# Hand-synchronised fp32r hi/lo kernel for one Fourier-mixing and squared-ReLU FFN block, with weights streamed through a four-slot ring

A Trainium2 kernel in raw Bass, reviewed for correctness before it was run.

## The reference

~~~python
import math
import jax
import jax.numpy as jnp
from jax import lax
import numpy as np
D_MODEL = 2048
BATCH = 1
SEQ = 512
DEPTH = 1
GRID_W = 64
CTX_LEN = 256
N_MIXERS = 4
NORM_EPS = 1e-6
D_FF = 4 * D_MODEL
N_ADA = 6
FNO_GROUPS = 4
GMLP_CHUNK = 128
GMLP_HEADS = 16
GMLP_WIDTH = D_MODEL
DIFF_HEADS = 8
DIFF_HEAD_DIM = D_MODEL // DIFF_HEADS // 2
DIFF_BLOCK_Q = 128
ROPE_THETA = 10000.0
GLA_HEADS = 4
GLA_DK = D_MODEL // 2
GLA_DV = D_MODEL
GLA_DK_HEAD = GLA_DK // GLA_HEADS
GLA_DV_HEAD = GLA_DV // GLA_HEADS
GLA_GATE_RANK = 16
GLA_TAU = 16.0
GLA_CHUNK = 64
GLA_IN = 2 * GLA_DK + 2 * GLA_DV + 2 * GLA_GATE_RANK
kernel_name = 'hybrid_interleaved_fourier_gmlp_diffattn_gla_dit'
def _layer_count(kind):
    return len(range(kind, DEPTH, N_MIXERS))
def _rmsnorm(x, g, eps=NORM_EPS):
    xf = x.astype(jnp.float32)
    y = xf * lax.rsqrt(jnp.mean(xf * xf, axis=-1, keepdims=True) + eps)
    return (y * g.astype(jnp.float32)).astype(x.dtype)
def _layernorm(x, g, b, eps=1e-5):
    xf = x.astype(jnp.float32)
    mu = jnp.mean(xf, axis=-1, keepdims=True)
    xc = xf - mu
    var = jnp.mean(xc * xc, axis=-1, keepdims=True)
    return (xc * lax.rsqrt(var + eps) * g.astype(jnp.float32) + b.astype(jnp.float32)).astype(x.dtype)
def _modulate(x, g, shift, scale):
    return _rmsnorm(x, g) * (1 + scale) + shift
def _sq_relu_mlp(h, w_in, w_out):
    return jnp.square(jax.nn.relu(h @ w_in)) @ w_out
def fourier_mix(h, w_out):
    b, n, d = h.shape
    hg = h.astype(jnp.float32).reshape(b, n, FNO_GROUPS, d // FNO_GROUPS)
    f = jnp.fft.fftn(hg, axes=(1, 3), norm='ortho').real
    return f.reshape(b, n, d).astype(h.dtype) @ w_out
def chunk_gmlp(h, w_in, ln_g, ln_b, w_s, b_s, w_out):
    b, n, _ = h.shape
    z = jax.nn.gelu(h @ w_in, approximate=False)
    u, v = jnp.split(z, 2, axis=-1)
    v = _layernorm(v, ln_g, ln_b)
    vc = v.reshape(b, n // GMLP_CHUNK, GMLP_CHUNK, GMLP_HEADS, GMLP_WIDTH // GMLP_HEADS)
    s = jnp.einsum('hpq,bcqhe->bcphe', w_s, vc) + b_s.T[:, :, None]
    return (u * s.reshape(b, n, GMLP_WIDTH)) @ w_out
def _axial_rope(n, head_dim):
    rows = n // GRID_W
    row = jnp.broadcast_to(jnp.arange(rows)[:, None], (rows, GRID_W)).reshape(-1).astype(jnp.float32)
    col = jnp.broadcast_to(jnp.arange(GRID_W)[None, :], (rows, GRID_W)).reshape(-1).astype(jnp.float32)
    n_freq = head_dim // 4
    inv = ROPE_THETA ** (-jnp.arange(n_freq, dtype=jnp.float32) / n_freq)
    ang = jnp.concatenate([row[:, None] * inv, col[:, None] * inv], axis=-1)
    return jnp.cos(ang), jnp.sin(ang)
def _apply_rope(x, cos, sin):
    x1, x2 = jnp.split(x, 2, axis=-1)
    cos = cos.astype(x.dtype)
    sin = sin.astype(x.dtype)
    return jnp.concatenate([x1 * cos - x2 * sin, x1 * sin + x2 * cos], axis=-1)
def diff_attention(hx, hc, w_in, lam_vecs, subln_g, w_out, lam_init):
    b, n, d = hx.shape
    nh, hd = DIFF_HEADS, DIFF_HEAD_DIM
    def qkv(h):
        l = h.shape[1]
        q, k, v = jnp.split(h @ w_in, 3, axis=-1)
        q = q.reshape(b, l, nh, 2, hd).transpose(0, 2, 3, 1, 4)
        k = k.reshape(b, l, nh, 2, hd).transpose(0, 2, 3, 1, 4)
        v = v.reshape(b, l, nh, 2 * hd).transpose(0, 2, 1, 3)
        return q, k, v
    qx, kx, vx = qkv(hx)
    qc, kc, vc = qkv(hc)
    cos, sin = _axial_rope(n, hd)
    qx = _apply_rope(qx, cos, sin)
    kx = _apply_rope(kx, cos, sin)
    lam = (jnp.exp(jnp.sum(lam_vecs[0].astype(jnp.float32) * lam_vecs[1].astype(jnp.float32)))
           - jnp.exp(jnp.sum(lam_vecs[2].astype(jnp.float32) * lam_vecs[3].astype(jnp.float32)))
           + lam_init)
    scale = hd ** -0.5
    def attend(q, k, v):
        s = jnp.einsum('bhcqd,bhckd->bhcqk', q, k, preferred_element_type=jnp.float32) * scale
        p = jax.nn.softmax(s, axis=-1)
        a = p[:, :, 0] - lam * p[:, :, 1]
        return jnp.einsum('bhqk,bhkv->bhqv', a.astype(v.dtype), v)
    oc = attend(qc, kc, vc)
    k_all = jnp.concatenate([kx, kc], axis=3)
    v_all = jnp.concatenate([vx, vc], axis=2)
    nb = n // DIFF_BLOCK_Q
    q_blocks = jnp.moveaxis(qx.reshape(b, nh, 2, nb, DIFF_BLOCK_Q, hd), 3, 0)
    ox = lax.map(lambda qb: attend(qb, k_all, v_all), q_blocks)
    ox = jnp.moveaxis(ox, 0, 2).reshape(b, nh, n, 2 * hd)
    def finish(o):
        o = _rmsnorm(o, subln_g) * (1 - lam_init)
        return o.transpose(0, 2, 1, 3).reshape(b, o.shape[2], d) @ w_out
    return finish(ox), finish(oc)
def _gla_scan(q, k, v, g, s0):
    b, nh, l, _ = q.shape
    nc = l // GLA_CHUNK
    mask = jnp.tril(jnp.ones((GLA_CHUNK, GLA_CHUNK), dtype=bool))
    def to_chunks(t):
        return jnp.moveaxis(t.reshape(b, nh, nc, GLA_CHUNK, t.shape[-1]), 2, 0)
    def step(s, inp):
        qc, kc, vc, gc = inp
        bcum = jnp.cumsum(gc, axis=-2)
        blast = bcum[..., -1:, :]
        q_dec = qc * jnp.exp(bcum)
        k_inv = kc * jnp.exp(-bcum)
        k_tail = kc * jnp.exp(blast - bcum)
        att = jnp.where(mask, jnp.einsum('bhtd,bhsd->bhts', q_dec, k_inv), 0.0)
        o = jnp.einsum('bhtd,bhdv->bhtv', q_dec, s) + jnp.einsum('bhts,bhsv->bhtv', att, vc)
        s_new = jnp.exp(blast)[..., 0, :, None] * s + jnp.einsum('bhsd,bhsv->bhdv', k_tail, vc)
        return s_new, o
    s_final, o = lax.scan(step, s0, (to_chunks(q), to_chunks(k), to_chunks(v), to_chunks(g)))
    return jnp.moveaxis(o, 0, 2).reshape(b, nh, l, v.shape[-1]), s_final
def _gla_final_state(k, v, g):
    bcum = jnp.cumsum(g, axis=2)
    return jnp.einsum('bhsd,bhsv->bhdv', k * jnp.exp(bcum[:, :, -1:] - bcum), v)
def gla_mix(hx, hc, w_in, w_gate_up, b_gate, norm_g, w_out, need_ctx_out):
    b = hx.shape[0]
    splits = [GLA_DK, 2 * GLA_DK, 2 * GLA_DK + GLA_DV, 2 * GLA_DK + 2 * GLA_DV,
              2 * GLA_DK + 2 * GLA_DV + GLA_GATE_RANK]
    def project(h):
        l = h.shape[1]
        def heads(t, e):
            return t.reshape(b, l, GLA_HEADS, e).transpose(0, 2, 1, 3).astype(jnp.float32)
        q, k, v, r, gd_f, gd_b = jnp.split(h @ w_in, splits, axis=-1)
        def log_gate(gd, j):
            z = (gd @ w_gate_up[j] + b_gate[j]).astype(jnp.float32)
            return heads(jax.nn.log_sigmoid(z) / GLA_TAU, GLA_DK_HEAD)
        q = heads(q, GLA_DK_HEAD) * (GLA_DK_HEAD ** -0.5)
        return q, heads(k, GLA_DK_HEAD), heads(v, GLA_DV_HEAD), r, log_gate(gd_f, 0), log_gate(gd_b, 1)
    def flip(t):
        return jnp.flip(t, axis=2)
    def finish(o, r):
        o = _rmsnorm(o.astype(r.dtype), norm_g)
        l = o.shape[2]
        o = o.transpose(0, 2, 1, 3).reshape(b, l, GLA_DV)
        return (o * jax.nn.silu(r)) @ w_out
    qx, kx, vx, rx, gfx, gbx = project(hx)
    qc, kc, vc, rc, gfc, gbc = project(hc)
    zeros = jnp.zeros((b, GLA_HEADS, GLA_DK_HEAD, GLA_DV_HEAD), jnp.float32)
    if need_ctx_out:
        oc_f, sc_f = _gla_scan(qc, kc, vc, gfc, zeros)
        oc_b, sc_b = _gla_scan(flip(qc), flip(kc), flip(vc), flip(gbc), zeros)
        oc = finish(oc_f + flip(oc_b), rc)
    else:
        sc_f = _gla_final_state(kc, vc, gfc)
        sc_b = _gla_final_state(flip(kc), flip(vc), flip(gbc))
        oc = None
    ox_f, _ = _gla_scan(qx, kx, vx, gfx, sc_f)
    ox_b, _ = _gla_scan(flip(qx), flip(kx), flip(vx), flip(gbx), sc_b)
    return finish(ox_f + flip(ox_b), rx), oc
def setup_inputs(seed: int = 0) -> dict:
    key = jax.random.key(seed)
    keys = iter(jax.random.split(key, 32))
    f32 = jnp.float32
    d = D_MODEL
    def nrm(shape, scale):
        return jax.random.normal(next(keys), shape, f32) * scale
    def gain(shape):
        return 1.0 + 0.05 * jax.random.normal(next(keys), shape, f32)
    n_a, n_b, n_c, n_d = (_layer_count(m) for m in range(N_MIXERS))
    return {
        'x': nrm((BATCH, SEQ, d), 1.0),
        'c': nrm((BATCH, d), 1.0),
        'ctx': nrm((BATCH, CTX_LEN, d), 1.0),
        'c_ctx': nrm((d,), 1.0),
        'w_ada': nrm((DEPTH, d, N_ADA * d), 0.5 * d ** -0.5),
        'b_ada': nrm((DEPTH, N_ADA * d), 0.02),
        'g_norm_mix': gain((DEPTH, d)),
        'g_norm_ffn': gain((DEPTH, d)),
        'w_ffn_in': nrm((DEPTH, d, D_FF), d ** -0.5),
        'w_ffn_out': nrm((DEPTH, D_FF, d), D_FF ** -0.5),
        'g_final': gain((d,)),
        'fno_w_out': nrm((n_a, d, d), d ** -0.5),
        'gmlp_w_in': nrm((n_b, d, 2 * GMLP_WIDTH), d ** -0.5),
        'gmlp_ln_g': gain((n_b, GMLP_WIDTH)),
        'gmlp_ln_b': nrm((n_b, GMLP_WIDTH), 0.02),
        'gmlp_w_s': nrm((n_b, GMLP_HEADS, GMLP_CHUNK, GMLP_CHUNK), GMLP_CHUNK ** -0.5),
        'gmlp_b_s': gain((n_b, GMLP_HEADS, GMLP_CHUNK)),
        'gmlp_w_out': nrm((n_b, GMLP_WIDTH, d), GMLP_WIDTH ** -0.5),
        'diff_w_in': nrm((n_c, d, 3 * d), d ** -0.5),
        'diff_lambda': nrm((n_c, 4, DIFF_HEAD_DIM), 0.1),
        'diff_subln_g': gain((n_c, 2 * DIFF_HEAD_DIM)),
        'diff_w_out': nrm((n_c, d, d), d ** -0.5),
        'gla_w_in': nrm((n_d, d, GLA_IN), d ** -0.5),
        'gla_w_gate_up': nrm((n_d, 2, GLA_GATE_RANK, GLA_DK), GLA_GATE_RANK ** -0.5),
        'gla_b_gate': nrm((n_d, 2, GLA_DK), 0.1),
        'gla_norm_g': gain((n_d, GLA_DV_HEAD)),
        'gla_w_out': nrm((n_d, GLA_DV, d), GLA_DV ** -0.5),
    }
def reference(x, c, ctx, c_ctx, w_ada, b_ada, g_norm_mix, g_norm_ffn, w_ffn_in, w_ffn_out, g_final,
              fno_w_out, gmlp_w_in, gmlp_ln_g, gmlp_ln_b, gmlp_w_s, gmlp_b_s, gmlp_w_out,
              diff_w_in, diff_lambda, diff_subln_g, diff_w_out,
              gla_w_in, gla_w_gate_up, gla_b_gate, gla_norm_g, gla_w_out):
    silu_c = jax.nn.silu(c)
    silu_cc = jax.nn.silu(c_ctx)
    for i in range(DEPTH):
        kind, j = i % N_MIXERS, i // N_MIXERS
        last = i == DEPTH - 1
        mod_x = (silu_c @ w_ada[i] + b_ada[i])[:, None, :]
        mod_c = silu_cc @ w_ada[i] + b_ada[i]
        sh1, sc1, ga1, sh2, sc2, ga2 = jnp.split(mod_x, N_ADA, axis=-1)
        ch1, cs1, cg1, ch2, cs2, cg2 = jnp.split(mod_c, N_ADA, axis=-1)
        hx = _modulate(x, g_norm_mix[i], sh1, sc1)
        hc = _modulate(ctx, g_norm_mix[i], ch1, cs1)
        if kind == 0:
            ox, oc = fourier_mix(hx, fno_w_out[j]), fourier_mix(hc, fno_w_out[j])
        elif kind == 1:
            gp = (gmlp_w_in[j], gmlp_ln_g[j], gmlp_ln_b[j], gmlp_w_s[j], gmlp_b_s[j], gmlp_w_out[j])
            ox, oc = chunk_gmlp(hx, *gp), chunk_gmlp(hc, *gp)
        elif kind == 2:
            lam_init = 0.8 - 0.6 * math.exp(-0.3 * i)
            ox, oc = diff_attention(hx, hc, diff_w_in[j], diff_lambda[j], diff_subln_g[j],
                                    diff_w_out[j], lam_init)
        else:
            ox, oc = gla_mix(hx, hc, gla_w_in[j], gla_w_gate_up[j], gla_b_gate[j], gla_norm_g[j],
                             gla_w_out[j], not last)
        x = x + ga1 * ox
        x = x + ga2 * _sq_relu_mlp(_modulate(x, g_norm_ffn[i], sh2, sc2), w_ffn_in[i], w_ffn_out[i])
        if not last:
            ctx = ctx + cg1 * oc
            ctx = ctx + cg2 * _sq_relu_mlp(_modulate(ctx, g_norm_ffn[i], ch2, cs2), w_ffn_in[i], w_ffn_out[i])
    return _rmsnorm(x, g_final)
_drawn_inputs = setup_inputs
def setup_inputs(seed=0):
    import zlib
    import numpy as np
    out = dict(_drawn_inputs(seed))
    spreads = {}
    factors = {'g_norm_mix': 4.867, 'g_norm_ffn': 3.326}
    for name, (base, spread) in spreads.items():
        noise = np.random.default_rng([zlib.crc32(name.encode()), seed]).standard_normal(out[name].shape)
        drawn = base * np.exp(spread * noise) if base else spread * noise
        out[name] = jnp.asarray(drawn.astype(out[name].dtype))
    for name, factor in factors.items():
        out[name] = (out[name] * factor).astype(out[name].dtype)
    return out
~~~

## The kernel

A first version; none has passed the check yet.

The kernel computes the whole DiT block on one core. The adaLN vectors are built on VectorE as running multiply-adds and finished by ones-matmuls; the token and channel DFTs, the mixing matmul and the FFN run as three fp32r matmuls over hi/lo splits to keep near-fp32 accuracy. All weights pass through a four-slot `raw` ring loaded by the sync queue, and those of mix, up and down also through a two-slot split buffer `wsp`. SBUF regions and all eight PSUM banks are reused by phase, and the last seven FFN chunks run in a per-engine loop with semaphore targets computed from the trip number.

~~~python
import math
from contextlib import ExitStack
import numpy as np
import concourse.bass as bass
from concourse import mybir
def fourier_ffn_block(nc, x, c, w_ada, vectors, bias_rows, g_final, w_mix, w_ffn_in, w_ffn_out,
                      seq_table, chan_table, identity, out):
    F32, F32R = mybir.dt.float32, mybir.dt.float32r
    ALU, ACT = mybir.AluOpType, mybir.ActivationFunctionType
    P = 128
    N, D = x.shape
    FF = w_ffn_in.shape[1]
    TT = N // P
    DT = D // P
    GROUPS = 4
    GD = D // GROUPS
    GT = GD // P
    HALF = N // 2
    COLS = 512
    UK = 4
    UNIT = UK * COLS
    DB = D // COLS
    CH = 1024
    CHUNKS = FF // CH
    HT = CH // P
    RAW = 4
    WS = 2
    EPS = 1e-6
    NORM = 1.0 / math.sqrt(N * GD)
    assert N == GD == COLS and D == UNIT
    SHIFT1, SCALE1, GATE1, SHIFT2, SCALE2, GATE2 = range(6)
    units = [("seq", i) for i in range(2)]
    units += [("ada", SCALE1, k) for k in range(DT)]
    units += [("chan", i) for i in range(4)]
    units += [("ada", SHIFT1, k) for k in range(DT)]
    units += [("ada", GATE1, k) for k in range(DT)]
    second = [("ada", SHIFT2, k) for k in range(DT)] + [("ada", SCALE2, k) for k in range(DT)]
    mix_units = [(d, q) for d in range(DB) for q in range(DT // UK)]
    per_mix = len(second) // len(mix_units)
    for i, (d, q) in enumerate(mix_units):
        units += [("mix", d, q)] + second[per_mix * i:per_mix * (i + 1)]
    HB = CH // COLS
    up_units = [("up", g, q) for g in range(HB) for q in range(DT // UK)]
    down_units = [("down", 0, 0), ("down", 1, 0), ("down", 0, 1), ("down", 1, 1),
                  ("down", 2, 0), ("down", 2, 1), ("down", 3, 0), ("down", 3, 1)]
    chunk_units = up_units + down_units
    UP_END = [1 + max(j for j, w in enumerate(chunk_units) if w[:2] == ("up", g)) for g in range(HB)]
    DOWN_END = [1 + max(j for j, w in enumerate(chunk_units) if w[:2] == ("down", d)) for d in range(DB)]
    MODS1 = 5
    MODS_READY = MODS1 + DT + 3
    per_up = DT // len(up_units)
    FIRST_CHUNK = len(units)
    for i, w in enumerate(up_units):
        units += [w] + [("ada", GATE2, k) for k in range(per_up * i, per_up * (i + 1))]
    units += down_units
    LATER = len(units)
    CU = len(chunk_units)
    assert CU % RAW == 0 and CU % WS == 0 and len(mix_units) % WS == 0
    MU = len(mix_units)
    ada_order = [w for w in units if w[0] == "ada"]
    weight_order = [w for w in units if w[0] in ("mix", "up", "down")]
    position = {w: u for u, w in enumerate(units[:FIRST_CHUNK])}
    position.update({("c0",) + w if w[0] in ("up", "down") else w: FIRST_CHUNK + i
                     for i, w in enumerate(units[FIRST_CHUNK:])})
    def unit_at(chunk, j):
        if isinstance(chunk, int) and chunk == 0:
            return position[("c0",) + chunk_units[j]]
        return (chunk - 1) * CU + (LATER + j)
    def slot_of(chunk, j):
        return unit_at(0, j) % RAW if isinstance(chunk, int) and chunk == 0 else (LATER + j) % RAW
    def uses_of(chunk, j):
        if isinstance(chunk, int) and chunk == 0:
            return unit_at(0, j) // RAW
        return (chunk - 1) * (CU // RAW) + (LATER + j) // RAW
    ada_v = w_ada.rearrange("(k p) n -> p k n", p=P)
    mix_v = w_mix.rearrange("(k p) n -> p k n", p=P)
    up_v = w_ffn_in.rearrange("(k p) n -> p k n", p=P)
    down_v = w_ffn_out.rearrange("(k p) n -> p k n", p=P)
    with ExitStack() as ctx:
        top = [nc.sbuf_base + (-nc.sbuf_base) % 32]
        def region(words):
            at = top[0]
            top[0] += (4 * words + 31) // 32 * 32
            assert top[0] <= nc.sbuf_usable_end
            return at
        def place(name, shape, dt, at, skip=0):
            return nc.alloc_sbuf_tensor_at(name, shape, dt, offset=at + 4 * skip)
        at_x, at_acts, at_hid, at_w = (region(TT * D), region(2 * DT * N), region(2 * HT * N),
                                       region(2 * WS * UNIT))
        at_raw, at_gate, at_acc, at_tmp = region(RAW * UNIT), region(D), region(D), region(D)
        xres = place("xres", [P, TT, D], F32, at_x)
        acts = place("acts", [P, DT, 2, N], F32R, at_acts)
        spec = place("spec", [P, DT, N], F32, at_acts, skip=DT * N)
        hid = place("hid", [P, HT, 2, N], F32R, at_hid)
        seqt = place("seqt", [P, 2, TT, N], F32R, at_hid)
        modp = place("modp", [P, 2, 2, GT, N], F32R, at_hid)
        acc_b = place("acc_b", [P, D], F32, at_hid, skip=2 * HT * N - D)
        normed = place("normed", [P, TT, D], F32, at_hid)
        wsp = place("wsp", [P, WS, 2, UK, COLS], F32R, at_w)
        xsp = place("xsp", [P, 2, 2, TT, GD], F32R, at_w)
        chant = place("chant", [P, 4, GT, GD], F32R, at_w)
        raw = place("raw", [P, RAW, UNIT], F32, at_raw)
        gate = place("gate", [P, D], F32, at_gate)
        acc_a = place("acc_a", [P, D], F32, at_acc)
        gfin = place("gfin", [P, D], F32, at_acc)
        junk = place("junk", [P, D], F32, at_tmp)
        relu = place("relu", [P, 2, COLS], F32, at_tmp)
        square = place("square", [P, 2, COLS], F32, at_tmp, skip=2 * COLS)
        gated = place("gated", [P, TT, COLS], F32, at_tmp)
        four = place("four", [P, 2, N], F32, at_tmp)
        odd = place("odd", [P, 2, HALF], F32, at_tmp, skip=2 * N)
        hmod = place("hmod", [P, 2, N], F32, at_tmp)
        def small(name, shape):
            words = int(np.prod(shape[1:]))
            return place(name, shape, F32, region(words))
        ident = small("ident", [P, P])
        ones = small("ones", [P, P])
        vecs = small("vecs", [P, P])
        vec_t = small("vec_t", [P, P])
        c_rows = small("c_rows", [DT, P])
        c_exp = small("c_exp", [P, DT])
        c_den = small("c_den", [P, DT])
        c_t = small("c_t", [P, DT])
        silu = small("silu", [P, DT])
        mods = small("mods", [P, 6, DT])
        ssq = small("ssq", [P, 3, TT])
        rms = small("rms", [P, 3, TT])
        mean = small("mean", [P, 3, TT])
        inv = small("inv", [P, 3, TT])
        brow = gate[0:1, :]
        banks = ctx.enter_context(nc.psum_tensor("banks", [P, 8, COLS], F32))
        def sem(name):
            return ctx.enter_context(nc.semaphore(name))
        const_in = sem("const_in")
        brow_in = sem("brow_in")
        x_in = [sem(f"x_in{t}") for t in range(TT)]
        raw_full = [sem(f"raw_full{s}") for s in range(RAW)]
        ones_set = sem("ones_set")
        turned = sem("turned")
        vec_ready = sem("vec_ready")
        exp_done = sem("exp_done")
        silu_step = sem("silu_step")
        silu_ready = sem("silu_ready")
        sq_done = sem("sq_done")
        mean_done = sem("mean_done")
        rms_done = sem("rms_done")
        inv_done = sem("inv_done")
        xhi_done, xlo_done = sem("xhi_done"), sem("xlo_done")
        table_ready = sem("table_ready")
        spec_sum, spec_done = sem("spec_sum"), sem("spec_done")
        gemv_step = sem("gemv_step")
        col_sum = sem("col_sum")
        mod_step = sem("mod_step")
        spec_mod = sem("spec_mod")
        modp_hi, modp_lo = sem("modp_hi"), sem("modp_lo")
        chan_sum = sem("chan_sum")
        odd_zero, odd_done = sem("odd_zero"), sem("odd_done")
        four_done, four_hi, four_lo = sem("four_done"), sem("four_hi"), sem("four_lo")
        gate_ready = sem("gate_ready")
        w_hi, w_lo, w_used = sem("w_hi"), sem("w_lo"), sem("w_used")
        y_read = sem("y_read")
        x_updated = sem("x_updated")
        norm_done = sem("norm_done")
        h2_turned = sem("h2_turned")
        hmod_done, h2_hi, h2_lo = sem("hmod_done"), sem("h2_hi"), sem("h2_lo")
        h_relu, h_square, h_hi, h_lo = sem("h_relu"), sem("h_square"), sem("h_hi"), sem("h_lo")
        gfin_in = sem("gfin_in")
        y_normed = sem("y_normed")
        stored = sem("stored")
        HALVES = 2 * HB
        Y1 = DB
        block = ctx.enter_context(nc.Block())
        @block.sync
        def _(sp):
            def unit_source(w, chunk):
                if w[0] == "seq":
                    return seq_table[w[1]].rearrange("(t p) n -> p t n", p=P)
                if w[0] == "chan":
                    return chan_table[w[1]].rearrange("(t p) n -> p t n", p=P)
                if w[0] == "ada":
                    return ada_v[:, w[2], w[1] * D:(w[1] + 1) * D]
                if w[0] == "mix":
                    return mix_v[:, UK * w[2]:UK * (w[2] + 1), COLS * w[1]:COLS * (w[1] + 1)]
                if w[0] == "up":
                    return up_v[:, UK * w[2]:UK * (w[2] + 1),
                                bass.ds(chunk * CH + COLS * w[1], COLS)]
                return down_v[:, bass.ds(chunk * HT + UK * w[2], UK), COLS * w[1]:COLS * (w[1] + 1)]
            def consumed(w):
                if w[0] == "ada":
                    return gemv_step, ada_order.index(w) + 1
                if w[0] in ("seq", "chan"):
                    return table_ready, (0 if w[0] == "seq" else 2) + w[1] + 1
                return w_lo, weight_order.index(w) + 1
            def load(w, slot, chunk=0):
                src = unit_source(w, chunk)
                dst = raw[:, slot, :]
                if len(src.shape) == 3:
                    dst = dst.rearrange("p (a n) -> p a n", a=src.shape[1])
                sp.dma_start(dst, src).then_inc(raw_full[slot], 16)
            for t in range(TT):
                sp.dma_start(xres[:, t, :], x[t * P:(t + 1) * P, :]).then_inc(x_in[t], 16)
            for u, w in enumerate(units):
                if u >= RAW:
                    sp.wait_ge(*consumed(units[u - RAW]))
                load(w, u % RAW)
            with sp.Fori(1, CHUNKS) as chunk:
                for j, w in enumerate(chunk_units):
                    sp.wait_ge(w_lo, chunk * CU + (MU + j - RAW + 1))
                    load(w, slot_of(chunk, j), chunk)
        @block.gpsimd
        def _(pool):
            pool.dma_start(brow, bias_rows[0:1, :]).then_inc(brow_in, 16)
            pool.wait_ge(x_updated, DB)
            pool.dma_start(brow, bias_rows[1:2, :]).then_inc(brow_in, 16)
            pool.wait_ge(col_sum, 6)
            pool.dma_start(gfin[:, :], g_final.to_broadcast([P, D])).then_inc(gfin_in, 16)
        @block.scalar
        def _(act):
            act.dma_start(ident[:, :], identity).then_inc(const_in, 16)
            act.dma_start(vecs[:, :], vectors).then_inc(const_in, 16)
            act.dma_start(c_rows[:, :], c).then_inc(const_in, 16)
            act.wait_ge(vec_ready, 1)
            nc.scalar.activation(c_exp[:, :], c_t[:, :], ACT.Exp, scale=-1.0).then_inc(exp_done, 1)
            def root(stage):
                act.wait_ge(mean_done, stage + 1)
                nc.scalar.activation(rms[:, stage, :], mean[:, stage, :], ACT.Sqrt).then_inc(rms_done, 1)
            for t in range(TT):
                act.wait_ge(x_in[t], 16)
                if t >= 1:
                    act.wait_ge(sq_done, t)
                nc.scalar.activation(junk[:, :], xres[:, t, :], ACT.Square,
                                     accum_out=ssq[:, 0, t:t + 1]).then_inc(sq_done, 1)
            root(0)
            act.wait_ge(inv_done, 1)
            def evacuate_spec(d):
                act.wait_ge(spec_sum, d + 1)
                nc.scalar.activation(spec[:, d, :], banks[:, d % 4, :], ACT.Copy).then_inc(spec_done, 1)
            for q in range(GROUPS):
                if q >= 2:
                    act.wait_ge(spec_sum, GT * (q - 1))
                for t in range(TT):
                    nc.scalar.activation(xsp[:, q % 2, 0, t, :], xres[:, t, q * GD:(q + 1) * GD], ACT.Copy,
                                         scale=inv[:, 0, t:t + 1]).then_inc(xhi_done, 1)
                if q >= 1:
                    for d in range(GT * (q - 1), GT * q):
                        evacuate_spec(d)
            for d in range(GT * (GROUPS - 1), DT):
                evacuate_spec(d)
            def spec_high(g):
                act.wait_ge(spec_mod, g + 1)
                if g >= 2:
                    act.wait_ge(chan_sum, GT * (g - 1))
                nc.scalar.activation(modp[:, g % 2, 0, :, :], spec[:, GT * g:GT * (g + 1), :],
                                     ACT.Copy).then_inc(modp_hi, 1)
            spec_high(0)
            spec_high(1)
            for k in range(DT):
                act.wait_ge(chan_sum, k + 1)
                if k == 0:
                    act.wait_ge(odd_zero, 1)
                if k >= 2:
                    act.wait_ge(four_done, k - 1)
                nc.scalar.activation(odd[:, k % 2, 1:HALF], banks[:, 2 * (k % 2) + 1, 1:HALF],
                                     ACT.Copy).then_inc(odd_done, 1)
                act.wait_ge(four_done, k + 1)
                nc.scalar.activation(acts[:, k, 0, :], four[:, k % 2, :], ACT.Copy).then_inc(four_hi, 1)
                if k % GT == GT - 1 and k // GT + 2 < GROUPS:
                    spec_high(k // GT + 2)
            def weight_high(n, slot, uses, ws, used):
                act.wait_ge(raw_full[slot], (uses + 1) * 16)
                if used is not None:
                    act.wait_ge(w_used, used)
                nc.scalar.activation(wsp[:, ws, 0, :, :], raw[:, slot, :].rearrange("p (a n) -> p a n", a=UK),
                                     ACT.Copy).then_inc(w_hi, 1)
            act.wait_ge(chan_sum, DT)
            for n, w in enumerate(mix_units):
                u = position[("mix",) + w]
                weight_high(n, u % RAW, u // RAW, n % WS, n - WS + 1 if n >= WS else None)
                if n == 1:
                    act.wait_ge(col_sum, 3)
                    nc.scalar.activation(gate[:, :].rearrange("p (a n) -> p a n", a=DB),
                                         banks[:, 4:8, :], ACT.Copy).then_inc(gate_ready, 1)
            def chunk_high(chunk, j):
                weight_high(None, slot_of(chunk, j), uses_of(chunk, j), j % WS, MU + CU * chunk + j - WS + 1)
            chunk_high(0, 0)
            chunk_high(0, 1)
            for t in range(TT):
                act.wait_ge(x_updated, DB)
                act.wait_ge(sq_done, TT + t)
                nc.scalar.activation(junk[:, :], xres[:, t, :], ACT.Square,
                                     accum_out=ssq[:, 1, t:t + 1]).then_inc(sq_done, 1)
            root(1)
            act.wait_ge(mod_step, MODS_READY)
            for k in range(DT):
                act.wait_ge(h2_turned, k + 1)
                if k >= 2:
                    act.wait_ge(h2_lo, k - 1)
                nc.scalar.activation(hmod[:, k % 2, :], banks[:, 4 + k % 4, :], ACT.Identity,
                                     scale=mods[:, SCALE2, k:k + 1],
                                     bias=mods[:, SHIFT2, k:k + 1]).then_inc(hmod_done, 1)
                act.wait_ge(hmod_done, k + 1)
                nc.scalar.activation(acts[:, k, 0, :], hmod[:, k % 2, :], ACT.Copy).then_inc(h2_hi, 1)
            def hidden_relu(chunk, g, half):
                h = HALVES * chunk + 2 * g + half
                act.wait_ge(w_used, CU * chunk + (MU + UP_END[g]))
                if half == 0 and g == 0:
                    act.wait_ge(x_updated, Y1 + DB * chunk)
                if half == 0:
                    act.wait_ge(h2_lo, DT)
                if not isinstance(h, int) or h >= 1:
                    act.wait_ge(h_square, h)
                b = 4 * (g % 2) + 2 * half
                nc.scalar.activation(relu[:, :, :], banks[:, b:b + 2, :], ACT.Relu).then_inc(h_relu, 1)
            def hidden_high(chunk, g, half):
                h = HALVES * chunk + 2 * g + half
                act.wait_ge(h_square, h + 1)
                t = 4 * g + 2 * half
                nc.scalar.activation(hid[:, t:t + 2, 0, :], square[:, :, :], ACT.Copy).then_inc(h_hi, 1)
            def chunk_body(chunk):
                for j in range(CU):
                    if not (isinstance(chunk, int) and chunk == 0 and j < 2):
                        if j == DT // UK + 1 or j == 2 * (DT // UK) + 1:
                            if j == 2 * (DT // UK) + 1 and isinstance(chunk, int) and chunk == 0:
                                act.wait_ge(col_sum, 6)
                                nc.scalar.activation(gate[:, :].rearrange("p (a n) -> p a n", a=DB),
                                                     banks[:, 0:4, :], ACT.Copy).then_inc(gate_ready, 1)
                            hidden_relu(chunk, j // (DT // UK) - 1, 0)
                        chunk_high(chunk, j)
                        if j == DT // UK + 1 or j == 2 * (DT // UK) + 1:
                            g = j // (DT // UK) - 1
                            hidden_relu(chunk, g, 1)
                            hidden_high(chunk, g, 0)
                            hidden_high(chunk, g, 1)
            chunk_body(0)
            with act.Fori(1, CHUNKS) as chunk:
                chunk_body(chunk)
            for t in range(TT):
                act.wait_ge(x_updated, Y1 + DB * CHUNKS)
                act.wait_ge(sq_done, 2 * TT + t)
                nc.scalar.activation(junk[:, :], xres[:, t, :], ACT.Square,
                                     accum_out=ssq[:, 2, t:t + 1]).then_inc(sq_done, 1)
            root(2)
            for t in range(TT):
                act.wait_ge(y_normed, t + 1)
                act.dma_start(out[t * P:(t + 1) * P, :], xres[:, t, :]).then_inc(stored, 16)
            act.wait_ge(stored, 16 * TT)
        @block.vector
        def _(dve):
            nc.vector.memset(ones[:, :], 1.0).then_inc(ones_set, 1)
            dve.wait_ge(turned, 1)
            nc.vector.tensor_copy(c_t[:, :], banks[:, 1, 0:DT]).then_inc(vec_ready, 1)
            nc.vector.tensor_copy(vec_t[:, :], banks[:, 0, 0:P]).then_inc(vec_ready, 1)
            dve.wait_ge(exp_done, 1)
            nc.vector.tensor_scalar(c_den[:, :], c_exp[:, :], 1.0, None, ALU.add).then_inc(silu_step, 1)
            dve.wait_ge(silu_step, 1)
            nc.vector.reciprocal(c_exp[:, :], c_den[:, :]).then_inc(silu_step, 1)
            dve.wait_ge(silu_step, 2)
            nc.vector.tensor_tensor(silu[:, :], c_t[:, :], c_exp[:, :], ALU.mult).then_inc(silu_ready, 1)
            def inverse(stage):
                dve.wait_ge(sq_done, (stage + 1) * TT)
                nc.vector.tensor_scalar(mean[:, stage, :], ssq[:, stage, :], 1.0 / D, EPS,
                                        ALU.mult, ALU.add).then_inc(mean_done, 1)
                dve.wait_ge(rms_done, stage + 1)
                nc.vector.reciprocal(inv[:, stage, :], rms[:, stage, :]).then_inc(inv_done, 1)
                dve.wait_ge(inv_done, stage + 1)
            steps = [0]
            def gemv(j, k):
                u = position[("ada", j, k)]
                s = u % RAW
                acc = acc_a if j in (SCALE1, GATE1, SHIFT2, GATE2) else acc_b
                if steps[0] == 0:
                    dve.wait_ge(silu_ready, 1)
                if k == 0 and j in (GATE1, SHIFT2, GATE2):
                    dve.wait_ge(col_sum, {GATE1: 1, SHIFT2: 3, GATE2: 4}[j])
                if k == 0 and j == SCALE2:
                    dve.wait_ge(chan_sum, DT)
                dve.wait_ge(raw_full[s], (u // RAW + 1) * 16)
                if k == 0:
                    ins = nc.vector.tensor_scalar(acc[:, :], raw[:, s, :], silu[:, 0:1], None, ALU.mult)
                else:
                    dve.wait_ge(gemv_step, steps[0])
                    ins = nc.vector.scalar_tensor_tensor(acc[:, :], raw[:, s, :], silu[:, k:k + 1], acc[:, :],
                                                         ALU.mult, ALU.add)
                ins.then_inc(gemv_step, 1)
                steps[0] += 1
            def table(dst, w):
                u = position[w]
                dve.wait_ge(raw_full[u % RAW], (u // RAW + 1) * 16)
                nc.vector.tensor_copy(dst, raw[:, u % RAW, :].rearrange("p (a n) -> p a n", a=UK))\
                    .then_inc(table_ready, 1)
            def x_low(q):
                for t in range(TT):
                    dve.wait_ge(xhi_done, TT * q + t + 1)
                    nc.vector.scalar_tensor_tensor(
                        xsp[:, q % 2, 1, t, :], xres[:, t, q * GD:(q + 1) * GD], inv[:, 0, t:t + 1],
                        xsp[:, q % 2, 0, t, :].bitcast(F32), ALU.mult, ALU.subtract).then_inc(xlo_done, 1)
            for i in range(2):
                table(seqt[:, i, :, :], ("seq", i))
            gemv(SCALE1, 0)
            inverse(0)
            for q in range(GROUPS):
                x_low(q)
                for k in range(1 + 4 * q, min(5 + 4 * q, DT)):
                    gemv(SCALE1, k)
            dve.wait_ge(spec_sum, DT)
            for i in range(4):
                table(chant[:, i, :, :], ("chan", i))
            for k in range(DT):
                gemv(SHIFT1, k)
            def add_bias(j, bank, col):
                nc.vector.tensor_tensor(mods[:, j, :], banks[:, bank, col:col + DT],
                                        vec_t[:, j * DT:(j + 1) * DT], ALU.add).then_inc(mod_step, 1)
            def times_gain(j, gain):
                nc.vector.scalar_tensor_tensor(mods[:, j, :], mods[:, j, :], 1.0, gain, ALU.add,
                                               ALU.mult).then_inc(mod_step, 1)
            dve.wait_ge(col_sum, 2)
            dve.wait_ge(vec_ready, 2)
            add_bias(SCALE1, 4, 0)
            add_bias(SHIFT1, 5, 0)
            dve.wait_ge(mod_step, 2)
            times_gain(SCALE1, vec_t[:, 6 * DT:7 * DT])
            dve.wait_ge(mod_step, 3)
            nc.vector.tensor_scalar(mods[:, SCALE1, :], mods[:, SCALE1, :], NORM, None, ALU.mult)\
                .then_inc(mod_step, 1)
            nc.vector.tensor_scalar(mods[:, SHIFT1, :], mods[:, SHIFT1, :], N * NORM, None, ALU.mult)\
                .then_inc(mod_step, 1)
            dve.wait_ge(mod_step, MODS1)
            dve.wait_ge(spec_done, DT)
            nc.vector.memset(odd[:, :, 0:1], 0.0).then_inc(odd_zero, 1)
            scaled = [0]
            def modulate(g):
                for d in range(GT * g, GT * (g + 1)):
                    nc.vector.tensor_scalar(spec[:, d, :], spec[:, d, :], mods[:, SCALE1, d:d + 1], None,
                                            ALU.mult).then_inc(mod_step, 1)
                    scaled[0] += 1
                dve.wait_ge(mod_step, MODS1 + scaled[0])
                zero = spec[:, GT * g:GT * (g + 1), 0:1].rearrange("p a b -> p (a b)")
                nc.vector.tensor_tensor(zero, zero, mods[:, SHIFT1, GT * g:GT * (g + 1)], ALU.add)\
                    .then_inc(spec_mod, 1)
            def spec_low(g):
                dve.wait_ge(modp_hi, g + 1)
                nc.vector.tensor_tensor(modp[:, g % 2, 1, :, :], spec[:, GT * g:GT * (g + 1), :],
                                        modp[:, g % 2, 0, :, :].bitcast(F32), ALU.subtract)\
                    .then_inc(modp_lo, 1)
            def four_tile(k):
                dve.wait_ge(odd_done, k + 1)
                even = banks[:, 2 * (k % 2), :]
                if k >= 2:
                    dve.wait_ge(four_lo, k - 1)
                    dve.wait_ge(four_hi, k - 1)
                nc.vector.tensor_tensor(four[:, k % 2, 0:HALF], even[:, 0:HALF], odd[:, k % 2, :],
                                        ALU.subtract)
                nc.vector.tensor_tensor(four[:, k % 2, N - 1:HALF:-1], even[:, 1:HALF],
                                        odd[:, k % 2, 1:HALF], ALU.add)
                nc.vector.tensor_copy(four[:, k % 2, HALF:HALF + 1], even[:, HALF:HALF + 1])\
                    .then_inc(four_done, 1)
                dve.wait_ge(four_hi, k + 1)
                nc.vector.tensor_tensor(acts[:, k, 1, :], four[:, k % 2, :], acts[:, k, 0, :].bitcast(F32),
                                        ALU.subtract).then_inc(four_lo, 1)
            modulate(0)
            modulate(1)
            spec_low(0)
            modulate(2)
            modulate(3)
            spec_low(1)
            for k in range(DT):
                four_tile(k)
                gemv(GATE1, k)
                if k % GT == GT - 1 and k // GT + 2 < GROUPS:
                    spec_low(k // GT + 2)
            def weight_low(slot, ws, n):
                dve.wait_ge(w_hi, n + 1)
                nc.vector.tensor_tensor(wsp[:, ws, 1, :, :],
                                        raw[:, slot, :].rearrange("p (a n) -> p a n", a=UK),
                                        wsp[:, ws, 0, :, :].bitcast(F32), ALU.subtract).then_inc(w_lo, 1)
            def update_x(y, b, d, gates, done):
                dve.wait_ge(w_used, done)
                dve.wait_ge(gate_ready, gates)
                if not isinstance(y, int) or y >= 1:
                    dve.wait_ge(x_updated, y)
                cols = slice(COLS * d, COLS * (d + 1))
                nc.vector.tensor_tensor(gated[:, :, :], banks[:, b:b + 4, :],
                                        gate[:, cols].unsqueeze(1).to_broadcast([P, TT, COLS]),
                                        ALU.mult).then_inc(y_read, 1)
                dve.wait_ge(y_read, y + 1)
                nc.vector.tensor_tensor(xres[:, :, cols], xres[:, :, cols], gated[:, :, :],
                                        ALU.add).then_inc(x_updated, 1)
            dve.wait_ge(four_lo, DT)
            for n, w in enumerate(mix_units):
                u = position[("mix",) + w]
                weight_low(u % RAW, n % WS, n)
                for j, k in [s[1:] for s in second[per_mix * n:per_mix * (n + 1)]]:
                    gemv(j, k)
                if n % (DT // UK) == 1 and n > DT // UK:
                    y = n // (DT // UK) - 1
                    update_x(y, 4 * (y % 2), y, 1, (y + 1) * (DT // UK))
            weight_low(slot_of(0, 0), 0, MU)
            weight_low(slot_of(0, 1), 1, MU + 1)
            update_x(DB - 1, 4, DB - 1, 1, MU)
            dve.wait_ge(col_sum, 5)
            add_bias(SHIFT2, 0, 0)
            add_bias(SCALE2, 0, DT)
            dve.wait_ge(mod_step, MODS_READY - 1)
            times_gain(SCALE2, vec_t[:, 7 * DT:8 * DT])
            dve.wait_ge(x_updated, DB)
            inverse(1)
            for t in range(TT):
                nc.vector.tensor_scalar(normed[:, t, :], xres[:, t, :], inv[:, 1, t:t + 1], None, ALU.mult)\
                    .then_inc(norm_done, 1)
            for k in range(DT):
                dve.wait_ge(h2_hi, k + 1)
                nc.vector.tensor_tensor(acts[:, k, 1, :], hmod[:, k % 2, :], acts[:, k, 0, :].bitcast(F32),
                                        ALU.subtract).then_inc(h2_lo, 1)
            def hidden_square(chunk, g, half):
                h = HALVES * chunk + 2 * g + half
                dve.wait_ge(h_relu, h + 1)
                if not isinstance(h, int) or h >= 1:
                    dve.wait_ge(h_lo, h)
                nc.vector.tensor_tensor(square[:, :, :], relu[:, :, :], relu[:, :, :], ALU.mult)\
                    .then_inc(h_square, 1)
            def hidden_low(chunk, g, half):
                h = HALVES * chunk + 2 * g + half
                dve.wait_ge(h_hi, h + 1)
                t = 4 * g + 2 * half
                nc.vector.tensor_tensor(hid[:, t:t + 2, 1, :], square[:, :, :], hid[:, t:t + 2, 0, :].bitcast(F32),
                                        ALU.subtract).then_inc(h_lo, 1)
            def chunk_body(chunk):
                first = isinstance(chunk, int) and chunk == 0
                for j in range(CU):
                    hidden = j == DT // UK + 1 or j == 2 * (DT // UK) + 1
                    g = j // (DT // UK) - 1
                    if hidden:
                        hidden_square(chunk, g, 0)
                    if not (first and j < 2):
                        weight_low(slot_of(chunk, j), j % WS, MU + CU * chunk + j)
                    if hidden:
                        hidden_low(chunk, g, 0)
                        hidden_square(chunk, g, 1)
                        hidden_low(chunk, g, 1)
                    if first and j < len(up_units):
                        for k in range(per_up * j, per_up * (j + 1)):
                            gemv(GATE2, k)
                    if j == 1 and not first:
                        update_x(DB * chunk + (Y1 - 1), 4, DB - 1, 2, CU * chunk + MU)
                    for d in range(DB - 1):
                        if j == DOWN_END[d] + 1:
                            update_x(DB * chunk + (Y1 + d), 4 * (d % 2), d, 2, CU * chunk + (MU + DOWN_END[d]))
            chunk_body(0)
            with dve.Fori(1, CHUNKS) as chunk:
                chunk_body(chunk)
            update_x(Y1 + DB * CHUNKS - 1, 4, DB - 1, 2, MU + CU * CHUNKS)
            inverse(2)
            dve.wait_ge(gfin_in, 16)
            for t in range(TT):
                nc.vector.scalar_tensor_tensor(xres[:, t, :], xres[:, t, :], inv[:, 2, t:t + 1], gfin[:, :],
                                               ALU.mult, ALU.mult).then_inc(y_normed, 1)
        @block.tensor
        def _(pe):
            def product(bank, w_hi_ap, w_lo_ap, m_hi, m_lo, first, last):
                nc.tensor.matmul(bank, w_hi_ap, m_hi, start=first, stop=False)
                nc.tensor.matmul(bank, w_hi_ap, m_lo, start=False, stop=False)
                return nc.tensor.matmul(bank, w_lo_ap, m_hi, start=False, stop=last)
            pe.wait_ge(const_in, 48)
            nc.tensor.transpose(banks[:, 0, 0:P], vecs[:, :], ident[:, :])
            nc.tensor.transpose(banks[:, 1, 0:DT], c_rows[:, :], ident[0:DT, 0:DT]).then_inc(turned, 1)
            pe.wait_ge(vec_ready, 2)
            pe.wait_ge(table_ready, 2)
            for q in range(GROUPS):
                pe.wait_ge(xlo_done, TT * (q + 1))
                for d in range(GT * q, GT * (q + 1)):
                    if d >= 4:
                        pe.wait_ge(spec_done, d - 3)
                    cols = slice(P * (d % GT), P * (d % GT + 1))
                    for t in range(TT):
                        mm = product(banks[:, d % 4, :], xsp[:, q % 2, 0, t, cols], xsp[:, q % 2, 1, t, cols],
                                     seqt[:, 0, t, :], seqt[:, 1, t, :], t == 0, t == TT - 1)
                    mm.then_inc(spec_sum, 1)
            def column_sums(acc, bank, col):
                for d in range(DT):
                    mm = nc.tensor.matmul(banks[:, bank, col + d:col + d + 1], acc[:, P * d:P * (d + 1)],
                                          ones[:, 0:1], start=(d == 0 and col == 0), stop=True, skip_group_check=True)
                mm.then_inc(col_sum, 1)
            def row_sums(acc, bank, rows):
                pe.wait_ge(brow_in, 16 * rows)
                for d in range(DB):
                    cols = slice(COLS * d, COLS * (d + 1))
                    nc.tensor.matmul(banks[:, bank + d, :], ones[0:1, :], brow[0:1, cols], start=True, stop=False)
                    mm = nc.tensor.matmul(banks[:, bank + d, :], ones[:, :], acc[:, cols], start=False, stop=True)
                mm.then_inc(col_sum, 1)
            pe.wait_ge(ones_set, 1)
            pe.wait_ge(gemv_step, DT)
            column_sums(acc_a, 4, 0)
            pe.wait_ge(gemv_step, 2 * DT)
            column_sums(acc_b, 5, 0)
            pe.wait_ge(table_ready, 6)
            for k in range(DT):
                g, kt = k // GT, k % GT
                pe.wait_ge(modp_lo, g + 1)
                if k >= 2:
                    pe.wait_ge(four_done, k - 1)
                else:
                    pe.wait_ge(spec_done, DT)
                cols = slice(P * kt, P * (kt + 1))
                even, odd_b = banks[:, 2 * (k % 2), 0:HALF + 2], banks[:, 2 * (k % 2) + 1, 0:HALF]
                for d in range(GT):
                    product(even, chant[:, 0, d, cols], chant[:, 1, d, cols], modp[:, g % 2, 0, d, 0:HALF + 2],
                            modp[:, g % 2, 1, d, 0:HALF + 2], d == 0, d == GT - 1)
                for d in range(GT):
                    mm = product(odd_b, chant[:, 2, d, cols], chant[:, 3, d, cols], modp[:, g % 2, 0, d, HALF:],
                                 modp[:, g % 2, 1, d, HALF:], d == 0, d == GT - 1)
                mm.then_inc(chan_sum, 1)
            def token_unit(b, ws, n, left, q, k_tiles):
                pe.wait_ge(w_lo, n + 1)
                for kk in range(UK):
                    k = UK * q + kk
                    for t in range(TT):
                        tok = slice(P * t, P * (t + 1))
                        mm = product(banks[:, b + t, :], left[:, k, 0, tok], left[:, k, 1, tok],
                                     wsp[:, ws, 0, kk, :], wsp[:, ws, 1, kk, :], k == 0, k == k_tiles - 1)
                mm.then_inc(w_used, 1)
            pe.wait_ge(four_lo, DT)
            for n, (d, q) in enumerate(mix_units):
                if q == 0:
                    if d == 1:
                        pe.wait_ge(gate_ready, 1)
                    if d >= 2:
                        pe.wait_ge(y_read, d - 1)
                token_unit(4 * (d % 2), n % WS, n, acts, q, DT)
                if n == 0:
                    pe.wait_ge(gemv_step, 3 * DT)
                    row_sums(acc_a, 4, 1)
            pe.wait_ge(y_read, DB - 1)
            pe.wait_ge(gemv_step, 5 * DT)
            column_sums(acc_a, 0, 0)
            column_sums(acc_b, 0, DT)
            pe.wait_ge(norm_done, TT)
            for k in range(DT):
                if k >= 4:
                    pe.wait_ge(hmod_done, k - 3)
                for t in range(TT):
                    mm = nc.tensor.transpose(banks[:, 4 + k % 4, P * t:P * (t + 1)],
                                             normed[:, t, P * k:P * (k + 1)], ident[:, :])
                mm.then_inc(h2_turned, 1)
            def chunk_body(chunk):
                first = isinstance(chunk, int) and chunk == 0
                for j, (what, a, q) in enumerate(chunk_units):
                    n = MU + CU * chunk + j
                    b = 4 * (a % 2)
                    if what == "up":
                        if q == 0:
                            pe.wait_ge(y_read, Y1 + DB * chunk - 1 + a)
                            if first and a == 0:
                                pe.wait_ge(mod_step, MODS_READY)
                        pe.wait_ge(w_lo, n + 1)
                        for kk in range(UK):
                            k = UK * q + kk
                            if first and a == 0:
                                pe.wait_ge(h2_lo, k + 1)
                            for f in range(4):
                                cols = slice(P * f, P * (f + 1))
                                mm = product(banks[:, b + f, :], wsp[:, j % WS, 0, kk, cols],
                                             wsp[:, j % WS, 1, kk, cols], acts[:, k, 0, :], acts[:, k, 1, :],
                                             k == 0, k == DT - 1)
                        mm.then_inc(w_used, 1)
                        if first and j == len(up_units) - 1:
                            pe.wait_ge(h_relu, 2)
                            pe.wait_ge(gemv_step, 6 * DT)
                            row_sums(acc_a, 0, 2)
                            pe.wait_ge(gate_ready, 2)
                    else:
                        if q == 0:
                            if a < 2:
                                pe.wait_ge(h_relu, HALVES * chunk + 2 * (a + 1))
                            else:
                                pe.wait_ge(y_read, Y1 + DB * chunk + a - 1)
                        pe.wait_ge(h_lo, HALVES * chunk + 2 * (q + 1))
                        token_unit(b, j % WS, n, hid, q, HT)
            chunk_body(0)
            with pe.Fori(1, CHUNKS) as chunk:
                chunk_body(chunk)
INPUTS = ("x", "c", "w_ada", "vectors", "bias_rows", "g_final", "w_mix", "w_ffn_in", "w_ffn_out",
          "seq_table", "chan_table", "identity")
def split12(a):
    hi = a.astype(np.float32).view(np.uint32)
    hi = ((hi + np.uint32(0x7FF) + ((hi >> 12) & 1)) & np.uint32(0xFFFFF000)).view(np.float32)
    return hi, (a - hi.astype(np.float64)).astype(np.float32)
def fourier_tables(n):
    a = np.arange(n)
    angle = 2 * np.pi * (np.outer(a, a) % n) / n
    cos, sin = np.cos(angle), np.sin(angle)
    half = n // 2
    seq = np.concatenate([cos[:, :half + 1], sin[:, 1:half]], axis=1)
    return np.stack(split12(seq)), np.stack(split12(cos) + split12(sin))
def kernel(**inputs):
    import concourse.bacc as bacc
    from concourse.bass_utils import run_bass_kernel_spmd
    a = {k: np.ascontiguousarray(np.asarray(v)) for k, v in inputs.items()}
    n, d = a["x"].shape[1:]
    b_ada = a["b_ada"][0]
    seq_table, chan_table = fourier_tables(n)
    data = {
        "x": a["x"][0], "c": a["c"].reshape(d // 128, 128), "w_ada": a["w_ada"][0],
        "vectors": np.concatenate([b_ada, a["g_norm_mix"][0], a["g_norm_ffn"][0]]).reshape(-1, 128),
        "bias_rows": np.stack([b_ada[2 * d:3 * d], b_ada[5 * d:6 * d]]),
        "g_final": a["g_final"].reshape(1, d), "w_mix": a["fno_w_out"][0],
        "w_ffn_in": a["w_ffn_in"][0], "w_ffn_out": a["w_ffn_out"][0],
        "seq_table": seq_table, "chan_table": chan_table, "identity": np.eye(128, dtype=np.float32),
    }
    data = {f"in_{k}": np.ascontiguousarray(data[k]) for k in INPUTS}
    nc = bacc.Bacc("TRN2", target_bir_lowering=False, num_devices=1, dynamic_dma_scratch_size=1024)
    aps = [nc.dram_tensor(k, v.shape, mybir.dt.from_np(v.dtype), kind="ExternalInput").ap()
           for k, v in data.items()]
    out = nc.dram_tensor("out", (n, d), mybir.dt.float32, kind="ExternalOutput").ap()
    fourier_ffn_block(nc, *aps, out)
    result = run_bass_kernel_spmd(nc, [data], core_ids=[0])
    return result.results[0]["out"].reshape(1, n, d)
~~~

## The check

The check is the build for the chip, then a run in the instruction-level simulator with its race detector on. The run must end, and the outputs must be finite and agree with the reference within bounds. The ways it can end:

A. it passes
B. a data race: two accesses to the same memory (SBUF, PSUM or DRAM) that nothing orders, a PSUM bank conflict among them
C. a semaphore race: a wait that different increments can meet, or an increment or clear that is not ordered with a wait and can change what the wait sees
D. deadlock or hang: instructions wait on each other for ever, whether the build finds the cycle, the simulator stops, or the run times out
E. NaN or inf turns up in an output or on the way
F. wrong values: finite, but they differ from the reference by more than the check allows
G. a read of memory that was never written or still holds another tile's data, or an access out of bounds
H. the build refuses the kernel: no space, an operand or instruction that the hardware rules do not allow, or a check of the builder such as low-precision accumulation
I. the chip stops the program with an error

## The review, before the run

Sizes: N=512, D=2048, TT=4, DT=16, MU=16, CU=16, FIRST_CHUNK=102, LATER=134. The regions take 221,184 bytes and the small tensors about 3,456, so about 224,640 bytes per partition. That fits 224 KiB less the 1 KiB scratch, and an assert guards it.

**Raw ring.**
- `raw_full[slot]` has one load in flight per slot. Unit u reloads only after `consumed(units[u - RAW])`.
- In the loop, chunk 1 j=0 waits `w_lo` ≥ 29. The previous user of slot 134%4=2 is unit 130, weight 28, so this is exact.
- `uses_of` gives (chunk-1)*4+(134+j)//4, which equals u//4.
- `w_lo` follows `w_hi`, so both readers are finished.
- `ada_order` matches VectorE's order of `gemv` calls, 96 in all.

**wsp.** ScalarE waits `w_used` ≥ n-1, which frees slot n%2. VectorE follows through `w_hi`. The earlier tenants `xsp` and `chant` are closed by `spec_sum` ≥ 16 and `chan_sum` ≥ 16.

**Aliases.**
- `acts[8..15]` lies over `spec`. Group 2 is overwritten from k=12, but `spec_low(3)` was issued after k=7, and the matmuls of k=12 already need `modp_lo` ≥ 4.
- `acc_b` (words 6144–8191 of `at_hid`) lies under the low half of `modp` slot 1. SHIFT1 is drained by `col_sum` ≥ 2 before `modulate`, and SCALE2 starts only after `chan_sum` ≥ 16. `normed` waits `col_sum` ≥ 5.
- `gated` covers `relu` and `square`. Updates run at j=1, 12, 13 and 15, hidden work at j=5 and 9. ScalarE's first ReLU waits `x_updated` ≥ 4+4c. The update at j=12 waits for a down unit that itself waited for `h_lo` ≥ 4c+4.
- `brow` is row 0 of `gate`. The second load waits `x_updated` ≥ 4, and the gate rewrite waits `col_sum` ≥ 6.
- `gfin` over `acc_a` also waits `col_sum` ≥ 6.

**PSUM.**
- Up g=0 uses banks 0–3 after `y_read` ≥ 3+4c; g=1 uses banks 4–7 after 4+4c.
- Down d=0 and d=1 wait for the ReLU reads; d=2 and d=3 wait `y_read` ≥ 5+4c and 6+4c.
- In chunk 0 the gate row sums wait `h_relu` ≥ 2, and the down units then wait `gate_ready` ≥ 2.
- The second `column_sums` in bank 0 uses no start flag. The Trainium skill's page "PSUM — Partial Sum Buffer" says a start clears the written bits of the whole bank, so columns 16–31 are overwritten cleanly.

**Counts.** `mod_step` reaches 5, 21 and 24, matching MODS1 and MODS_READY. `x_updated` reaches 4+32=36, matching the last stage. `w_used` reaches 144. `sq_done` is 4 per stage.

**Deadlock.** At j=12 VectorE waits `w_used` ≥ 27 (unit j=10), while TensorE's j=12 needs `y_read` ≥ 5 from that update; no cycle. In mix n=0, VectorE's `gemv(SHIFT2, 0)` needs `col_sum` 3. TensorE gives it after one unit that needs only `w_lo` 1.

**Same-engine hazards.** Every dependent read has a wait, among them those on `gemv_step`, `hmod_done`, `y_read` and `mod_step`. In `four_tile` only the third instruction increments `four_done`, which relies on in-order completion. The page "PSUM — Partial Sum Buffer" describes the VectorE queue as strict FIFO.

**Values and uninitialised reads.**
- The token table holds cos 0..256 and sin 1..255. Column 0 of the odd product is junk and is never copied; `odd[:, :, 0:1]` is zeroed. Column 257 of `even` is unread.
- `four` covers 0..255, 511..257 and 256.
- The shift enters only frequency 0, scaled N*NORM=1, and the rest is scaled 1/512.
- Hidden tile order 4g+2half+f matches the row order of `down_v`.

**Operands.** No VectorE instruction takes two PSUM inputs, and all start at partition 0. GpSimd only issues SBUF DMAs. Matmul widths 512, 258 and 256 fit one bank.

**Least trusted.** These are builder questions: the reversed slice `four[:, k % 2, N - 1:HALF:-1]`, the merge of a strided dimension with a size-1 dimension in `zero`, the many register-valued waits in the loop, and the 1 KiB DMA scratch. None contradicts a stated rule.

A 66%, B 8%, C 3%, D 5%, E 2%, F 5%, G 2%, H 8%, I 1%

Forecast: A

## The result

The version passed the check.

## Why

The run finished with values in bounds, so the build, the counts and the layouts held together. No earlier try or run with a part left out is shown. The slips below are worked out from the code and were not run.

**The `raw` ring.** A load waits for `consumed(units[u - RAW])`. For a streamed weight that is `w_lo`, and VectorE raises `w_lo` only after `dve.wait_ge(w_hi, n + 1)`, so both readers have finished. In the loop the wait is `chunk * CU + (MU + j - RAW + 1)`. For chunk 1, j=0 it gives 29, the count after weight 28, which is unit 130 in slot 2; unit 134 also uses slot 2. Waiting on `w_hi` instead would let a load overwrite data VectorE still subtracts from.

**The early pair of FFN units.** Both engines take chunk 0 units j=0 and j=1 before any GATE2 `gemv`. In load order these are units 102 and 105, with two GATE2 units between. The load of 105 waits for unit 101, a SCALE2 step that VectorE takes before this pair. With four GATE2 units between, the second would be unit 107 and wait for unit 103. VectorE reads unit 103 only after `weight_low(slot_of(0, 1), 1, MU + 1)`, so that would deadlock.

**Updates in a chunk.** The update for d=0 stands at j=12, after `weight_low` for j=12. It waits for unit j=10, and TensorE's unit j=12 waits `y_read` ≥ 5+4c, which that update gives. At j=14 it would follow `weight_low` for j=14. ScalarE's half of that step waits for unit j=12, closing a cycle.

**Shared scratch.** `gated` covers `relu` and `square`. On VectorE all four `hidden_low` calls of a chunk precede the j=12 update, and each waits `h_hi`. The next chunk's first ReLU waits `x_updated` ≥ 4+4c, reached by the update at j=1. Without that wait the order would rest on VectorE issuing the add before `weight_low` for j=2 and j=3, whose results TensorE needs before the ReLU's `w_used` target is met.

**`hid` across chunks.** The first ReLU of chunk c waits `w_used` ≥ 16c+20. TensorE works in order, so every down unit of chunk c-1 has then read `hid`.

**`gate` and `brow`.** They share row 0. The second bias load waits `x_updated` ≥ 4, and the gate rewrite waits `col_sum` ≥ 6, after the row sums have read `brow`.

**PSUM.** `column_sums(acc_a, 0, 0)` starts only at column 0, and `column_sums(acc_b, 0, DT)` never starts. The start clears the written bits of the whole bank, so the other columns are overwritten. Without it the sums would add to the old mix result in bank 0.

**Values.** The shift enters only frequency 0 with factor N*NORM = 1; the rest carries 1/512. The reversed write in `four_tile` fills 511 down to 257, matching `even` and `odd` 1 to 255.

**Not settled.** The pass does not show how close the values came to the bound, nor how much each wait contributes. Some may be redundant.

## On a chip

In `four_tile` only the third VectorE write raises `four_done`, so ScalarE's read of the first two pieces rests on VectorE finishing its writes in order. How the chip rounds the float32r halves, and how fast the kernel runs, rests on nothing shown.

## The review in hindsight

The forecast was right. What decided it was computing targets for concrete trips instead of reading the formulas: 29 for the first load in the loop, `w_used` 27 for the update at j=12, `x_updated` 36 at the end, and the `spec` lifetime up to k=12. The places it trusted least, the reversed slice, the merged `zero` view, the register-valued waits and the scratch size, all went through.

For `four_tile` it said the code "relies on in-order completion" and closed that by noting the VectorE queue is strict FIFO.

It did not trace the two FFN units split ahead of the GATE2 steps against the load order. That is a likely place for a deadlock, and it closes by counting units 101 to 105.

## What to carry to other kernels

When one ring feeds several consumers, write out the load order and each engine's consumption order, and check every early read against the unit whose release its load waits for. For waits computed from a loop counter, work out the first trip and the last with real numbers. Where memory regions or PSUM banks change tenant, name the last reader on every engine and the wait that covers it. Keep one DMA in flight per semaphore or wait for the full total, as `raw_full` and `const_in` do here, because a partial count does not say which bytes have landed.
